# A change to a kernel

A Trainium2 kernel in Tile. Each change is traced through the code before it is run; then its result is given, and at the end why.

## The inputs

From the reference program:

~~~python
D_MODEL = 1024
BATCH = 1
SEQ = 256
DEPTH = 1
CHUNK = 64
CONV_K = 4
GDN_HEADS = D_MODEL // 128
GDN_DK = 128
GDN_DV = 128
GDN_QK = GDN_HEADS * GDN_DK
GDN_V = GDN_HEADS * GDN_DV
GDN_CONV_CH = 2 * GDN_QK + GDN_V
SSD_P = 64
SSD_HEADS = D_MODEL // SSD_P
SSD_G = 2
SSD_N = 128
SSD_INNER = SSD_HEADS * SSD_P
SSD_BC = SSD_G * SSD_N
SSD_CONV_CH = SSD_INNER + 2 * SSD_BC
MIX_WIDTH = GDN_V + SSD_INNER
IN_WIDTH = GDN_CONV_CH + GDN_V + 2 * GDN_HEADS + SSD_INNER + SSD_CONV_CH + SSD_HEADS
N_EXPERTS = 32
TOP_K = 4
D_FF = D_MODEL
SWIGLU_ALPHA = 1.702
SWIGLU_LIMIT = 7.0
EXPERT_BLOCK = 128
EPS = 1e-6
_first_inputs = first_inputs
_narrow_inputs = first_inputs
NSA_HEADS = 8
NSA_KV_GROUPS = 2
NSA_HEADS_PER_GROUP = NSA_HEADS // NSA_KV_GROUPS
NSA_HEAD_DIM = 64
CMP_BLOCK = 32
CMP_STRIDE = 16
CMP_RATIO = CMP_BLOCK // CMP_STRIDE
CMP_HIDDEN = 256
SLC_BLOCK = 64
SLC_TOPK = 16
WINDOW = 512
Q_BLOCK = 128
GLA_HEADS = 4
GLA_KEY_DIM = 64
GLA_VAL_DIM = 128
GLA_RANK = 16
def setup_inputs(seed=0):
    out = dict(first_inputs(seed))
    for name, value in second_inputs(seed + 1).items():
        if name != "x":
            out[name + "_2"] = value
    return out
def setup_inputs(seed=0):
    import zlib
    import numpy as np
    out = dict(_drawn_inputs(seed))
    spreads = {}
    factors = {'ssd_d': 8.0,
     'g_mix_2': 8.0,
     'cmp_pos_k_2': 38.218,
     'cmp_w1_k_2': 4.803,
     'cmp_b1_k_2': 64.0,
     'cmp_w2_k_2': 4.559,
     'cmp_b2_k_2': 64.0,
     'cmp_pos_v_2': 33.275,
     'cmp_b1_v_2': 33.64,
     'cmp_b2_v_2': 33.611,
     'gla_b_a_2': 8.0,
     'gla_norm_g_2': 8.0,
     'g_ffn_2': 5.455,
     'b_grp_2': 64.0,
     'b_exp_2': 24.296,
     'g_final_2': 8.287}
    for name, (base, spread) in spreads.items():
        noise = np.random.default_rng([zlib.crc32(name.encode()), seed]).standard_normal(out[name].shape)
        drawn = base * np.exp(spread * noise) if base else spread * noise
        out[name] = jnp.asarray(drawn.astype(out[name].dtype))
    for name, factor in factors.items():
        out[name] = (out[name] * factor).astype(out[name].dtype)
    return out
~~~

## The kernel

This version passes the check below. Parts that the changes do not touch are left out, as marked.

~~~python
import math
from contextlib import ExitStack
from collections import deque
import numpy as np
import concourse.bass as bass
import concourse.tile as tile
from concourse import mybir
from concourse.bass import ds
from concourse._compat import with_exitstack
F32 = mybir.dt.float32
F32R = mybir.dt.float32r
I32 = mybir.dt.int32
# ... lines 13 to 17 left out
P = 128
T = 256
D = 1024
KD = 8
# ... lines 22 to 32 left out
    same = (row // 64) == (col // 64)
# ... lines 34 to 96 left out
class Stream:
    def __init__(self, nc):
        self.nc = nc
        self.todo, self.live, self.free = deque(), deque(), deque()
        self.held = deque()
# ... lines 102 to 107 left out
    def close(self, pool):
        self.free = deque(f for f in self.free if f[0] is not pool)
        self.out[pool] = sum(f[0] is pool for f in [c[1] for c in self.live] + list(self.held))
# ... lines 111 to 113 left out
        if slot[0] in self.out:
# ... lines 115 to 120 left out
    def add(self, phase, src, shape, parts=None, split=False):
        self.todo.append((phase, src, shape, parts, split))
    def fill(self):
        while self.todo and len(self.live) < self.cap:
            phase, src, shape, parts, split = self.todo[0]
            slot = next((f for f in self.free if phase in f[1]), None)
            if slot is None:
# ... lines 128 to 137 left out
            for i, ps in parts or [(slice(None), src)]:
# ... lines 139 to 148 left out
    def ready(self):
# ... lines 150 to 152 left out
        for i, (v, slot, sp) in enumerate(self.live):
# ... lines 154 to 157 left out
    def _split(self):
        t = self._next(True)
        if t is None:
# ... lines 161 to 185 left out
def run_all(*gens):
    for _ in turns(*gens):
        pass
def turns(*gens):
    gens = list(gens)
    while gens:
        for g in list(gens):
            if next(g, gens) is gens:
# ... lines 194 to 198 left out
def weave(main, *sides):
    due = [0.0] * len(sides)
    for _ in main:
        for i, (g, rate) in enumerate(sides):
            due[i] += rate
            while due[i] >= 1:
                due[i] -= 1
                next(g, None)
def kernel_body(ctx, tc, ins, consts, out):
# ... lines 208 to 213 left out
    ws = Stream(nc)
    def mm(o, l, r, start=True, stop=True):
        return nc.tensor.matmul(o, l, r, start=start, stop=stop)
    def warm(n, ins, src):
        with tc.issue_after(ins.ins):
            pt = bank()
            for _ in range(n):
                mm(pt, C("ident"), src)
    def tt(o, a, b, op=ALU.mult, eng=None):
        (eng or nc.vector).tensor_tensor(o, a, b, op=op)
    def act(o, i, f, **kw):
        nc.scalar.activation(o, i, f, **kw)
# ... lines 226 to 243 left out
    def vectors(st, rows, parts):
# ... lines 245 to 247 left out
        for n, cnt, src in parts:
            SP.dma_start(t[r:r + cnt], (ins[n][0:1] if src is None else src).rearrange("o (r q) -> (o r) q", q=P))
            offs[n] = (no + r, cnt)
            r += cnt
# ... lines 252 to 265 left out
    pA = Sides(tc, "pA", {"a4", "wh", "wl", "vT", "cf", "gb0", "gh", "ssx", "jkx", "ss", "rsv", "rsq", "rs"})
# ... lines 267 to 271 left out
    def split_into(src, hi, lo, eng=None, scale=None):
        if scale is None:
            act(hi, src, AF.Copy)
            tt(lo, src, hi.bitcast(F32), ALU.subtract, eng=eng)
        else:
            act(hi, src, AF.Copy, scale=scale)
            nc.vector.scalar_tensor_tensor(lo, src, scale, hi.bitcast(F32), op0=ALU.mult, op1=ALU.subtract)
    def splitter(pool):
        def f(w):
# ... lines 281 to 283 left out
            for i in range(NSPL):
                c = slice(i * n, (i + 1) * n)
                split_into(w[:, c], hi[:, c], lo[:, c], eng=None if i in k.spd else nc.gpsimd)
            return hi, lo
        return f
    ws.splitter = splitter(pA)
# ... lines 290 to 314 left out
    def row_rms(src, name, pool, jtag="a4", jbufs=None):
        ss = pool.tile([P, 2], F32, tag=name + "ss", name="ss")
        junk = pool.tile([P, D], F32, tag=jtag, bufs=jbufs or NA4, name="junk")
        for t in range(2):
            act(junk, src[:, t], AF.Square, accum_out=ss[:, t:t + 1])
        rs = pool.tile([P, 2], F32, tag=name + "rs", name="rs")
        rstd(rs, ss, 1.0 / D, pool, "rs")
        return rs
    def transpose_mod(dst, src, scale_col, shift_col):
        for kk in range(KD):
            pt = bank()
            for t in range(2):
                nc.tensor.transpose(pt[:, t * P:(t + 1) * P], src[t][:, kk * P:(kk + 1) * P], ident)
            if shift_col is not None:
# ... lines 329 to 339 left out
    def ada_first():
# ... lines 341 to 350 left out
        act(mr, pm, AF.Copy)
# ... lines 352 to 358 left out
    def ada_batch(b):
# ... lines 360 to 364 left out
        for kk in range(KD):
            while not ws.ready():
                yield
            w = ws.get()
            if acc is None:
# ... lines 370 to 386 left out
    for _ in range(NAD):
        next(a0)
# ... lines 389 to 393 left out
    for k2 in range(4):
# ... lines 395 to 398 left out
        act(h32[k2 // 2][:, (k2 % 2) * 2:(k2 % 2) * 2 + 2].rearrange("p a b -> p (a b)"), pt, AF.Copy)
    run_all(a0)
# ... lines 401 to 419 left out
    for n, cnt in (("gdn_a_log", 8), ("ssd_a_log", 16), ("gdn_dt_bias", 8), ("ssd_dt_bias", 16), ("ssd_d", 16)):
        SP.dma_start(rowsA[:, o:o + cnt], ins[n][0:1, :].to_broadcast([P, cnt]))
        ro[n] = rowsA[:, o:o + cnt]
        o += cnt
# ... lines 424 to 426 left out
    for kk in range(KD):
        h = h32[kk // 4][:, kk % 4]
        nc.vector.tensor_scalar(h, h, a1[:, kk:kk + 1], mcol[:, kk:kk + 1], op0=ALU.mult, op1=ALU.add)
        split_into(h, hT[0][:, kk], hT[1][:, kk], eng=nc.gpsimd if kk % 2 else None)
# ... lines 431 to 447 left out
    pB_cm = tc.tile_pool(name="pB", bufs=1, reuse_waits="tile")
    pB = pB_cm.__enter__()
    ps_cm = tc.tile_pool(name="psB", bufs=1, space=PSUM, reuse_waits="tile")
# ... lines 451 to 471 left out
def mixer1(k):
    nc, tc, ws, pA = k.nc, k.tc, k.ws, k.pA
    mm, mm3, tt, act, bank, C, ident = k.mm, k.mm3, k.tt, k.act, k.bank, k.C, k.ident
# ... lines 475 to 520 left out
    tt(es[:, 1], cm[:, 64:96], cm[:, 16:48], ALU.subtract)
# ... lines 522 to 526 left out
    def conv_silu(pj, wc, ct, nct, dst, bias=None):
        y = pA.tile([P, T], F32, tag="cv_y", bufs=2, name="cv_y")
        w = lambda j: wc[:, j * nct + ct:j * nct + ct + 1]
        if bias is None:
            act(y, pj, AF.Copy, scale=w(3))
        else:
            act(y, pj, AF.Identity, scale=w(3), bias=bias)
# ... lines 534 to 588 left out
    def emit(c, pj):
        if c < 8:
            xT = pA.tile([P, T], F32, tag="vT", bufs=2, name="xT")
            conv_silu(pj, cws, c, 12, xT, bias=hb[:, c:c + 1])
            pt = bank()
            for t in range(2):
                nc.tensor.transpose(pt[:, t * P:(t + 1) * P], xT[:, t * P:(t + 1) * P], ident)
                act(xs[t][:, c * P:(c + 1) * P], pt[:, t * P:(t + 1) * P], AF.Copy)
        else:
            conv_silu(pj, cws, c, 12, bc[:, c - 8], bias=hb[:, c:c + 1])
    ada1 = k.ada_batch(1)
    weave(proj_ch(6, emit), (ada1, RA[0]))
    def ssd():
        xdt = [a4(f"xdt{t}") for t in range(2)]
        for t in range(2):
            tt(h3(xdt[t]), h3(xs[t]), dt[:, t, :, None].to_broadcast([P, 16, 64]))
            tt(h3(xs[t]), h3(xs[t]), ro["ssd_d"][:, :, None].to_broadcast([P, 16, 64]), eng=nc.gpsimd)
        xw = a4("xw")
        tt(h3(xw), h3(xdt[0]), es4[:, 1, 0, :, None].to_broadcast([P, 16, 64]), eng=nc.gpsimd)
        yield
        st = a4("st")
        for g in range(2):
# ... lines 611 to 616 left out
            act(st[:, g * 512:(g + 1) * 512], pS, AF.Copy)
# ... lines 618 to 625 left out
        act(e16, C("eye32")[:48, 0:16], AF.Copy)
# ... lines 627 to 630 left out
        act(hl, pt[:48, :T], AF.Copy)
        tt(hl[32:48], pt[32:48, :T], hl[32:48].bitcast(F32), ALU.subtract)
        for g in range(2):
            m = [a4("m") for _ in range(2)]
            for q in range(4):
                pg = bank()
                for i in range(2):
                    h = g * 8 + q * 2 + i
                    mm(pg[:, i * T:(i + 1) * T], e16[:, h:h + 1].to_broadcast([48, P]), hl)
                    for t in range(2):
                        c0 = (q * 2 + i) * P
                        V.scalar_tensor_tensor(m[t][:, c0:c0 + P], pg[:, i * T + t * P:i * T + t * P + P], acum[:, t, h:h + 1],
                                               C("negT"), op0=ALU.subtract, op1=ALU.add)
# ... lines 644 to 671 left out
    def emit_kq(a):
        def f(h, pj):
# ... lines 674 to 676 left out
            for t in range(2):
# ... lines 678 to 680 left out
                if a == 0:
                    act(kd[t][:, h * P:(h + 1) * P], pt[:, t * P:(t + 1) * P], AF.Copy)
# ... lines 683 to 685 left out
    run_all(ada1)
    ys = xs
# ... lines 688 to 697 left out
    def gdn_prep():
        ls = pA.tile([P, 2, 16], F32, name="ls")
        act(ls, ssq, AF.Ln, bias=C("eps"))
# ... lines 701 to 703 left out
        V.scalar_tensor_tensor(rB, ls[:, :, 0:8], -0.5, gam, op0=ALU.mult, op1=ALU.subtract)
# ... lines 705 to 747 left out
        for t in range(2):
            o3 = kd[t].rearrange("p (h d) -> p h d", h=8)
            tt(o3, o3, eK[:, t, :, None].to_broadcast([P, 8, P]), eng=nc.gpsimd)
# ... lines 751 to 772 left out
        for b in (2, 4, 8, 16):
# ... lines 774 to 779 left out
            for hf in range(2):
# ... lines 781 to 783 left out
                tt(Yc[:, H], Yc[:, H], p2[:, :T], ALU.subtract)
# ... lines 785 to 789 left out
        for r in range(4):
            c0 = (r % 2) * 32
            tt(v3(Y)[R4[r], :, c0:c0 + 32], v3(Yc, 32)[R4[r]], b32[R4[r]], eng=nc.gpsimd)
        p1 = bank()
        for c in range(2):
# ... lines 795 to 798 left out
            act(Qc[a], p1[a], AF.Copy)
# ... lines 800 to 812 left out
    def ssd_gate():
        def emit(g, t, pj):
            g2 = twice_silu(pj)
            y = ys[t][:, g * 512:(g + 1) * 512]
            tt(y, y, g2, eng=nc.gpsimd)
            jk = pA.tile([P, 512], F32, tag="t2b", bufs=2, name="jk2")
            act(jk, y, AF.Square, accum_out=ssy[:, t * 2 + g:t * 2 + g + 1])
        yield from proj_wide(2, lambda part, kk, t: hT[part][:, kk, t * P:(t + 1) * P], emit)
# ... lines 821 to 828 left out
    def ssd_cat():
        for c in range(8):
# ... lines 831 to 834 left out
            act(cf, pt[:, :T], AF.Copy, scale=colv("ssd_norm_g")[:, c:c + 1])
# ... lines 836 to 839 left out
    def out_part(i, t, pj):
# ... lines 841 to 843 left out
        tt(x[:, t, sl], x[:, t, sl], d, ALU.add, eng=nc.gpsimd)
    ssd_out = proj_wide(2, lambda part, kk, t: cats[kk // 4][part][:, kk % 4, t * P:(t + 1) * P], out_part)
    vt = []
    def emit_v(h, pj):
# ... lines 848 to 852 left out
        for t in range(2):
            nc.tensor.transpose(pt[:, t * P:(t + 1) * P], vT[:, t * P:(t + 1) * P], ident)
            act(vt[t][:, h * P:(h + 1) * P], pt[:, t * P:(t + 1) * P], AF.Copy)
# ... lines 856 to 858 left out
    run_all(fill)
    S = a4("S")
# ... lines 861 to 871 left out
    def gdn_steps():
        for n in range(4):
# ... lines 874 to 880 left out
            for hg in range(2):
# ... lines 882 to 890 left out
                for h in HG[hg]:
                    V.scalar_tensor_tensor(r[R, ms(h)], pk[R, ms(h)], eA[R, t, h:h + 1], vt[t][R, h * P:(h + 1) * P], op0=ALU.mult, op1=ALU.subtract)
                for h in HG[hg]:
                    act(oq[Rx, ms(h)], pq[Rx, ms(h)], AF.Copy, scale=eC[Rx, t, h:h + 1])
# ... lines 895 to 897 left out
            for hg in range(2):
# ... lines 899 to 902 left out
                act(vn[R], pv[R], AF.Copy, scale=1.0 if n == 0 else -1.0)
# ... lines 904 to 938 left out
    run_all(fill, ada2)
# ... lines 940 to 967 left out
    l = lambda part, kk, t: catg[kk // 4][part][:, kk % 4, t * P:(t + 1) * P]
    run_all(proj_wide(1, l, emit.wide))
    run_all(proj_tok(2, l, lambda i, pj: emit(i + 2, pj)))
# ... lines 971 to 996 left out
def moe1_chunks(ws, ins):
    gu, dn = ins["moe_w_gu"], ins["moe_w_down"]
    for p in range(17):
        if p < 16:
            for kk in range(KD):
                for e in (2 * p, 2 * p + 1):
                    ws.add("B", gu[0, e, kk * P:(kk + 1) * P, :], (2048,))
# ... lines 1004 to 1012 left out
def router_logits(k, pool, add, tile, rw, n):
# ... lines 1014 to 1026 left out
    def turn(i):
# ... lines 1028 to 1033 left out
        for j in range(2):
            xT = tile()
            if j:
                k.act(xT, pt[:, T:], AF.Copy)
# ... lines 1038 to 1044 left out
    def logits(dst, bias):
        lT = tile()
        k.act(lT[:n], pl[:n, :T], AF.Copy)
        ss = pool.tile([P, 2], F32, name="ss")
        nc.vector.tensor_reduce(ss, ssx, axis=AX.X, op=ALU.add)
        k.rstd(k.rs2, ss, 1.0 / D, pool, "rs")
# ... lines 1051 to 1053 left out
        for t in range(2):
            nc.vector.scalar_tensor_tensor(dst[:, t], pt[:, t * P:t * P + n], k.rs2[:, t:t + 1], bias, op0=ALU.mult, op1=ALU.add)
    return emit, logits
def slots_of(k, pool, sel, pos):
    pp = k.bank()
    k.mm(pp[:, 0:64], k.C("strict"), sel.rearrange("p t e -> p (t e)"), stop=False)
    i = k.mm(pp[:, 32:64], k.Cb("ones"), sel[:, 0], start=False)
# ... lines 1061 to 1063 left out
    k.nc.vector.tensor_scalar(off, sel, -1e4, 1e4, op0=ALU.mult, op1=ALU.add)
    k.tt(pos, off, pp[:, :64].rearrange("p (t e) -> p t e", t=2), ALU.add)
def rounds_of(k, pool, sel, S):
    V = k.nc.vector
    E = P // S
    ng = 32 // E
    pp = k.bank()
    k.mm(pp[:, 0:32], k.Cb("ones"), sel[:, 0], stop=False)
    k.mm(pp[:, 0:32], k.Cb("ones"), sel[:, 1], start=False)
    gm = pool.tile([1, 3 * ng], F32, name="gm")
    V.tensor_reduce(gm[:, 0:ng], pp[0:1, 0:32].rearrange("p (g e) -> p g e", e=E), axis=AX.X, op=ALU.max)
    V.memset(gm[:, ng:2 * ng], 0.0)
    for c in range(1, T // S):
        V.scalar_tensor_tensor(gm[:, ng:2 * ng], gm[:, 0:ng], float(S * c), gm[:, ng:2 * ng], op0=ALU.is_gt, op1=ALU.add)
    V.tensor_reduce(gm[:, 2 * ng:2 * ng + 1], gm[:, ng:2 * ng], axis=AX.X, op=ALU.max)
    V.tensor_scalar(gm[:, 2 * ng:2 * ng + 1], gm[:, 2 * ng:2 * ng + 1], 0.0, float(ng), op0=ALU.is_gt, op1=ALU.mult)
    extra = pool.tile([1, ng], I32, name="extra")
    V.tensor_copy(extra, gm[:, ng:2 * ng])
    any_ = pool.tile([1, 1], I32, name="any")
    V.tensor_copy(any_, gm[:, 2 * ng:2 * ng + 1])
    return any_, extra
def down_rows(f):
    return slice(f // 2 * 256 + f % 2, (f // 2 + 1) * 256, 2)
class Moe:
    def __init__(self, k, pool, perm, acol, scol, pos, Gw, gate, F, S):
        self.__dict__.update(locals())
        x = k.x
        self.xo = pool.tile([P, 2, D], F32, name="xo")
        if perm:
            tiles = lambda a: a.rearrange("q t (p d) -> q t d p", d=KD)
        else:
            tiles = lambda a: a.rearrange("q t (d p) -> q t d p", p=P)
# ... lines 1096 to 1102 stand in the diff
        self.bias = None
        self.tick = lambda: None
    def select(self, ne, pos, base=None):
        k, pool, nc, S = self.k, self.pool, self.k.nc, self.S
        sel = pool.tile([P, 2, 4, 64], F32, tag="sel", bufs=1, name="sel").rearrange("p t a b -> p t (a b)")[:, :, :ne * S]
        s4 = sel.rearrange("p t (e s) -> p t e s", s=S)
        sh = [P, 2, ne, S]
        io = self.iota[:, None, None, :].to_broadcast(sh)
        pb = pos[:, :, :, None].to_broadcast(sh)
        for t in range(2):
            if base is None:
                k.tt(s4[:, t], io[:, t], pb[:, t], ALU.is_equal)
            else:
                nc.vector.scalar_tensor_tensor(s4[:, t], io[:, t], base, pb[:, t], op0=ALU.add, op1=ALU.is_equal)
        return sel
    def weigh(self, ne, sel, Gw):
        k, pool, nc, S = self.k, self.pool, self.k.nc, self.S
        s4 = sel.rearrange("p t (e s) -> p t e s", s=S)
        sg = pool.tile([P, 2, 4, 64], F32, tag="g1", bufs=2, name="sg").rearrange("p t a b -> p t (a b)")[:, :, :ne * S]
        for t in range(2):
            k.tt(sg[:, t].rearrange("p (e s) -> p e s", s=S), s4[:, t], Gw[:, t, :, None].to_broadcast([P, ne, S]))
        pt = k.bank()
        nh = ne * S // P
        for h in range(nh):
            for t in range(2):
                nc.tensor.transpose(pt[:, (h * 2 + t) * P:(h * 2 + t + 1) * P], sg[:, t, h * P:(h + 1) * P], k.ident)
        sgT = pool.tile([P, 2, T], F32, tag="sgT", bufs=2, name="sgT")
        k.act(sgT[:, :nh].rearrange("p h t -> p (h t)"), pt[:, :nh * T], AF.Copy)
        return sgT
    def over_rms(self, dst, sel):
        k = self.k
        k.act(dst[:, 0], sel[:, 0], AF.Copy, scale=k.rs2[:, 0:1])
        k.nc.vector.tensor_scalar(dst[:, 1], sel[:, 1], k.rs2[:, 1:2], None, op0=ALU.mult)
        return dst
    def gather(self, xe, rs, c0, n):
        k = self.k
        c = slice(c0, c0 + n)
        for d in range(KD):
            if n == P or d % 2 == 0:
                pg = k.bank()
            o = pg[:, d % 2 * T:d % 2 * T + n]
            for t in range(2):
                k.mm(o, self.src2[:, t, d], rs[:, t, c], start=(t == 0), stop=(t == 1))
            if self.scol is not None:
                k.act(xe[:, d, c], o, AF.Identity, scale=self.acol[:, d:d + 1], bias=self.scol[:, d:d + 1])
            else:
                k.act(xe[:, d, c], o, AF.Copy, scale=self.acol[:, d:d + 1])
            yield
    def xe_tile(self):
        return self.pool.tile([P, KD, T], F32, tag="xe", bufs=1, name="xe")
    def two_groups(self, q):
        ne = 2 * self.E
        es = slice(q * ne, (q + 1) * ne)
# ... lines 1156 to 1170 stand in the diff
                    for e in range(self.E):
                        k.mm(gu[j][S * e:S * e + S], xe[:, kk, x0 + S * e:x0 + S * e + S], w.gu(kk, j, e),
                             start=(kk == 0), stop=(oh is None and kk == KD - 1))
            w.step_done()
            self.tick()
        if oh is not None:
            for j in range(nj):
                r = slice(j // 2 * 64, j // 2 * 64 + 64)
                k.mm(gu[j], oh[r], self.bias[r, j % 2 * 512:j % 2 * 512 + 512], start=False)
        return gu
    def transposes(self, a):
        k = self.k
        nf = self.F // P
        aT = self.pool.tile([P, nf, P], F32, tag="aT", bufs=2, name="aT")
        for h in range(nf // 4):
            pt = k.bank()
            for i in range(4):
                f = h * 4 + i
                k.nc.tensor.transpose(pt[:, i * P:(i + 1) * P], a[:, down_rows(f)], k.ident)
            dst = aT[:, h * 4:h * 4 + 4].rearrange("p f s -> p (f s)")
            if h == 0:
                k.act(dst, pt, AF.Copy)
            else:
                k.nc.vector.tensor_copy(dst, pt)
        return aT
# ... lines 1196 to 1206 left out
        ys = self.pool.tile([P, 2, 512], F32, tag="ys", bufs=1, name="ys")
# ... lines 1208 to 1210 left out
    def scale_out(self, o, y, n):
        if self.gate is None:
            self.k.act(o, y, AF.Copy)
        else:
            self.k.tt(o, y, self.gate[:, n * 512:(n + 1) * 512])
    def down_last(self, aT, w, sgT, after):
        k, S = self.k, self.S
        nf = self.F // P
        ys = self.pool.tile([P, 2, 512], F32, tag="ys", bufs=1, name="ys")
        for n in range(2):
            y = k.bank("y", 2)
            for f0 in range(0, nf, w.lfs):
                w.lstep()
                for f in range(f0, f0 + w.lfs):
                    for e in range(self.E):
                        i = k.mm(y[S * e:S * e + S], aT[:, f, S * e:S * e + S], w.ldn(f, e), start=(f == 0), stop=(f == nf - 1))
                w.lstep_done()
                if WARM4[S == 32] and (n == 0 or f < nf - 1):
                    k.warm(WARM4[S == 32], i, k.ca[:, 0:512])
            self.scale_out(ys[:, n], y, n)
            self.combine(ys, sgT, (n,))
            after(n)
    def combine(self, ys, sgT, ns=(0, 1)):
        k = self.k
        for n in ns:
            for t in range(2):
                pc = k.bank()
# ... lines 1238 to 1260 stand in the diff
            if p == self.ng:
                self.down_last(prev[0], w, prev[1], after)
                return
            if prev is not None:
                ys = self.down(prev[0], w)
            if p < self.ng:
                aT = self.transposes(a)
            if prev is not None:
                self.combine(ys, prev[1])
            hook(p)
            prev = (aT, sgT[:, p % 2])
            if more:
                sgT = sgT2
    def rest(self, cnt, w):
        k, nc, tc, pool, S, E, ng = self.k, self.k.nc, self.k.tc, self.pool, self.S, self.E, self.ng
        any_, extra = cnt
        base = pool.tile([P, 1], F32, name="base")
        r_any = nc.values_load(any_, min_val=0, max_val=ng)
        with tc.For_i(0, r_any, 1) as g:
            nc.vector.memset(base, float(S))
            r = nc.values_load(extra[0:1, ds(g, 1)], min_val=0, max_val=T // S)
            with tc.For_i(0, r, 1):
                pd = pool.tile([P, 2, E], F32, tag="pd", bufs=1, name="pd")
                nc.vector.tensor_copy(pd, self.pos[:, :, ds(g * E, E)])
                gd = pool.tile([P, 2, E], F32, tag="gd", bufs=1, name="gd")
                nc.vector.tensor_copy(gd, self.Gw[:, :, ds(g * E, E)])
                sel = self.select(E, pd, base)
                xe = pool.tile([P, 1024], F32, tag="a", name="xr").rearrange("p (k n) -> p k n", k=KD)
                sgT = self.weigh(E, sel, gd)
                run_all(self.gather(xe, self.over_rms(sel, sel), 0, P))
                w.group = g
                gu = self.gate_up(xe, 0, w, self.onehot(g) if self.bias is not None else None)
                aT = self.transposes(self.act_fn(gu))
                self.combine(self.down(aT, w), sgT[:, 0])
                nc.vector.tensor_scalar(base, base, float(S), None, op0=ALU.add)
class Ring1:
    def __init__(self, ws):
        self.ws = ws
    def blocks(self, nj):
        return [([kk], range(nj)) for kk in range(KD)]
    def step(self):
        self.t = [self.ws.get() for _ in range(2)]
    def gu(self, kk, j, e):
        return self.t[e][:, j * 512:(j + 1) * 512]
    def step_done(self):
        self.ws.done(2)
    fs = 2
    def dstep(self):
        self.t = [self.ws.get() for _ in range(2)]
    def dn(self, f, n, e):
        c0 = f % 2 * 1024 + n * 512
        return self.t[e][:, c0:c0 + 512]
    def dstep_done(self):
        self.ws.done(2)
    lfs = 2
    def lstep(self):
        self.t = self.ws.get()
    def ldn(self, f, e):
        return self.t[:, 2 * e + f % 2]
    def lstep_done(self):
        self.ws.done()
class Load1:
    def __init__(self, k, pool, ins):
        self.k, self.pool, self.gu_w, self.dn_w = k, pool, ins["moe_w_gu"], ins["moe_w_down"]
    def load(self, src):
        self.t = self.pool.tile([P, 2, 512], F32, tag="ys", bufs=1, name="wr")
        self.k.nc.sync.dma_start(self.t, src.rearrange("e p n -> p e n"))
    def gu(self, kk, j, e):
        if e == 0:
            self.load(self.gu_w[0, ds(self.group * 2, 2), kk * P:(kk + 1) * P, j * 512:(j + 1) * 512])
        return self.t[:, e]
    def dn(self, f, n, e):
        if e == 0:
            self.load(self.dn_w[0, ds(self.group * 2, 2), down_rows(f), n * 512:(n + 1) * 512])
        return self.t[:, e]
    fs = 1
    def blocks(self, nj):
        return [([kk], range(nj)) for kk in range(KD)]
    def step(self):
        pass
    step_done = dstep = dstep_done = step
def onehot1(m):
    def f(p):
        oh = m.pool.tile([P, P], F32R, tag="oh", bufs=2, name="oh")
        for e in range(2):
            src = m.eye[:, 2 * p + e:2 * p + e + 1] if isinstance(p, int) else m.eye[:, ds(p * 2 + e, 1)]
            m.k.nc.vector.tensor_copy(oh[:, e * 64:(e + 1) * 64], src.to_broadcast([P, 64]))
        return oh
    return f
def act1(m):
    def f(gu):
        k, V, pool = m.k, m.k.nc.vector, m.pool
        a = pool.tile([P, 1024], F32, tag="a", name="a")
        for j in range(2):
            g = pool.tile([P, 512], F32, tag="g1", bufs=2, name="g")
            V.tensor_scalar(g, gu[j], 7.0, None, op0=ALU.min)
            k.act(g, g, AF.Silu, scale=1.702)
            u = pool.tile([P, 512], F32, tag="u1", name="u")
            V.tensor_scalar(u, gu[2 + j], 7.0, -7.0, op0=ALU.min, op1=ALU.max)
            V.scalar_tensor_tensor(a[:, j * 512:(j + 1) * 512], u, 1.0, g, op0=ALU.add, op1=ALU.mult)
        return a
    return f
def block1_moe(k, pool, more):
    nc, ins, ws, mm, tt, act, C = k.nc, k.ins, k.ws, k.mm, k.tt, k.act, k.C
    V, x = nc.vector, k.x
    lg = k.lg
    bsrc = pool.tile([P, 1024], F32, tag="a", name="bsrc")
    for i in range(4):
# ... lines 1369 to 1376 stand in the diff
    mr = pool.tile([P, 2, 32], F32, name="mr")
    G = pool.tile([P, 2, 32], F32, name="G")
    gs = pool.tile([P, 2], F32, name="gs")
    for t in range(2):
        V.max(t8[:, t], lg[:, t])
    V.tensor_scalar(nm, t8[:, :, 0], -1.0, None, op0=ALU.mult)
    V.memset(t8[:, :, 4:8], -3.0e38)
    for t in range(2):
        V.match_replace(mr[:, t], t8[:, t], lg[:, t], -2.0e38)
        act(G[:, t], lg[:, t], AF.Exp, bias=nm[:, t:t + 1])
    sel = pool.tile([P, 2, 32], F32, name="selm")
    V.tensor_scalar(sel, mr, -2.0e38, None, op0=ALU.is_equal)
    pos = pool.tile([P, 2, 32], F32, name="pos")
    slots_of(k, pool, sel, pos)
    tt(G, G, sel)
    V.tensor_reduce(gs, G, axis=AX.X, op=ALU.add)
    V.reciprocal(gs, gs)
    tt(G, G, gs[:, :, None].to_broadcast([P, 2, 32]))
    Gw = pool.tile([P, 2, 32], F32, name="Gw")
    V.tensor_scalar(Gw, G, 1.0 / 1.702, None, op0=ALU.mult)
    m = Moe(k, pool, False, k.a2, k.mcol[:, 16:24], pos, Gw, k.gb[1], 1024, 64)
# ... lines 1398 to 1403 stand in the diff
        if p == SWAP1:
            assert ws.closed(k.ring1)
            k.ring1_cm.__exit__(None, None, None)
            k.p2_cm = k.tc.tile_pool(name="p2", bufs=1, reuse_waits="tile", side="right")
            k.p2 = k.p2_cm.__enter__()
            tmp = lambda sh, n, dt=F32: pool.tile(sh, dt, tag="a" if sh[1:] == [1024] else n, name=n)
            k.loads2 = mixer2_loads(k, k.p2, tmp)
            m.tick = lambda: next(k.loads2, None)
        if p == BIAS1:
            bd = pool.tile([32, 1024], F32, tag="a", name="bd")
            nc.sync.dma_start(bd, ins["moe_b_down"][0])
            pt = k.bank()
            for t in range(2):
                nc.tensor.transpose(pt[:32, t * P:(t + 1) * P], G[:, t], k.ident)
            GT = pool.tile([32, T], F32, name="GT")
            V.tensor_copy(GT, pt[:32, :T])
            for t in range(2):
                for n in range(2):
                    pb = k.bank()
                    sl = slice(n * 512, (n + 1) * 512)
                    mm(pb, GT[:, t * P:(t + 1) * P], bd[:, sl])
# ... lines 1425 to 1432 stand in the diff
    def cols(w, c0, n):
        for c in range(c0, c0 + n, 256):
            ws.add("C", w[:, c:c + 256].rearrange("(k p) n -> p k n", p=P), (8, 256), split=True)
    def wide(w, c):
        for r in (0, 512):
            ws.add("C", w[r:r + 512, c:c + 512].rearrange("(k p) n -> p k n", p=P), (4, 512), split=True)
    cols(w, 768, 512)
    wide(w, 0)
    cols(w, 512, 256)
    gla = [w[:, c:c + 256].rearrange("(k p) n -> p k n", p=P) for c in (1304, 1560)]
    gla += [w[r:r + 512, 1816:2328].rearrange("(k p) n -> p k n", p=P) for r in (0, 512)]
    for i in range(4):
        ws.add("C", gla[i], (8, 256) if i < 2 else (4, 512), split=True)
        ws.add("C", ins[f"cmp_w1_{'kv'[i // 2]}_2"][0, (i % 2) * 1024:(i % 2 + 1) * 1024, :].rearrange("(k p) n -> p k n", p=P), (8, 256))
    cols(w, 2344, 2560)
    wn, wg = ins["w_proj_nsa_2"][0], ins["w_proj_gla_2"][0]
    for c in (0, 512):
        ws.add("C", None, (4, 512), [(slice(64 * g, 64 * g + 64), wn[256 * g:256 * g + 256, c:c + 512].rearrange("(j d) n -> d j n", d=64)) for g in range(2)], split=True)
    for c in (0, 512):
        ws.add("C", wg[:, c:c + 512].rearrange("(k p) n -> p k n", p=P), (4, 512), split=True)
    wide(ins["w_out_2"][0], 0)
    cols(ins["w_out_2"][0], 512, 512)
def mixer2_loads(k, p2, tmp):
    nc, ins, tt, act, C = k.nc, k.ins, k.tt, k.act, k.C
    V, Q = nc.vector, nc.sync
# ... lines 1458 to 1483 left out
    for n, cnt in (("g_mix_2", 8), ("g_ffn_2", 8), ("gla_norm_g_2", 4), ("cmp_b1_k_2", 2), ("cmp_b1_v_2", 2)):
        Q.dma_start(sb[r:r + cnt], ins[n].rearrange("o (r q) -> (o r) q", q=P))
        yield
        c.off[n] = (r, cnt)
        r += cnt
# ... lines 1489 to 1522 left out
    k.split_into(wsm, *c.wsm, eng=nc.gpsimd)
# ... lines 1524 to 1528 left out
    c.gu = p2.tile([P, KD], F32, name="gu")
    tt(c.gu, c.col[:, 0:8], c.col[:, 56:64])
# ... lines 1531 to 1539 left out
    V.tensor_scalar(kq, kq, 12582912.0, None, op0=ALU.subtract)
# ... lines 1541 to 1552 left out
    act(c.cos, ang, AF.Sin, scale=-1.0, bias=C("halfpi"))
# ... lines 1554 to 1556 left out
def mixer2(k, pool):
    nc, ins, ws, mm, mm3, tt, act, bank, C = k.nc, k.ins, k.ws, k.mm, k.mm3, k.tt, k.act, k.bank, k.C
# ... lines 1559 to 1564 left out
    ws.splitter = k.splitter(pool)
# ... lines 1566 to 1573 left out
    for n in range(2):
        sl = slice(n * 512, n * 512 + 512)
        for t in range(2):
            act(xf[t], x[:, t, sl], AF.Square, accum_out=s12[:, 0, t, n:n + 1])
            tt(xf[t], x[:, t, sl], c2.fg[:, sl], eng=None if n else nc.gpsimd)
# ... lines 1579 to 1587 left out
    k.rstd(r12, ss.rearrange("p a t -> p (a t)"), 1.0 / D, pool, "rs", eps=(EPS, 0.0))
# ... lines 1589 to 1592 left out
    uT = lambda part, kk: uh[part][kk // 4][:, kk % 4]
    for kk in range(KD):
# ... lines 1595 to 1597 left out
        split_into(pt[:, :T], uT(0, kk), uT(1, kk), scale=c2.gu[:, kk:kk + 1])
# ... lines 1599 to 1616 left out
    def proj_tok(n, emit, l=None):
        l = l or (lambda part, kk, t: uT(part, kk)[:, t * P:(t + 1) * P])
# ... lines 1619 to 1645 left out
    act(al[0:16], pa[0:16, :T], AF.Copy)
# ... lines 1647 to 1654 left out
    def gla_decay():
# ... lines 1656 to 1659 left out
        V.scalar_tensor_tensor(la, pl.rearrange("p (t d) -> p t d", t=2), -1.0, c2.ba[:, None, :].to_broadcast([P, 2, 256]), op0=ALU.mult, op1=ALU.subtract)
# ... lines 1661 to 1663 left out
        for j in range(2):
# ... lines 1665 to 1669 left out
            act(bT[:, j], pb[:, :T], AF.Copy, scale=-1.0 / 16.0)
        yield
    def rope(dst, src, ti, sc=None):
        n = src.shape[0]
        nh = src.shape[1]
# ... lines 1675 to 1677 left out
        a, b = src[:, :, 0:32], src[:, :, 32:64]
# ... lines 1679 to 1682 left out
        tt(dst[:, :, 0:32], t1, t2, ALU.subtract)
# ... lines 1684 to 1690 left out
    def emit_kv(b, pj):
        p3 = pj.rearrange("p (t n) -> p t n", t=2)
        act(vsw[:, b], p3[:, :, 128:256], AF.Copy)
# ... lines 1694 to 1698 left out
        act(kT[:, b], pt[:, :T], AF.Copy)
# ... lines 1700 to 1705 left out
    def emit_q(_, t, pj):
# ... lines 1707 to 1711 left out
        act(qT[:, :, t * P:(t + 1) * P], pt.rearrange("p (j q) -> p j q", j=4), AF.Copy)
    kc = tl([P, 2, 256], "p2", 4, "kc")
    def emit_c(i, pj):
        act(kc, pj.rearrange("p (t n) -> p t n", t=2), AF.Copy)
    u = lambda part, kk, t: uT(part, kk)[:, t * P:(t + 1) * P]
# ... lines 1717 to 1719 left out
    def compress():
# ... lines 1721 to 1729 left out
        for i, n in enumerate(("k", "v")):
            for g in range(2):
                src = pft[:, (i * 2 + g) * P:(i * 2 + g + 1) * P].rearrange("p (n m) -> p m n", m=8)
                for hf in range(2):
                    ms = slice(hf * 8, hf * 8 + 8)
                    tt(fl[:, i, ms, g * 15:g * 15 + 15], src[:, :, hf:hf + 15], colb(f"cmp_pos_{n}_2")[:, ms, None].to_broadcast([P, 8, 15]), ALU.add)
        yield
        ph = bank()
        for i in range(2):
            for hf in range(2):
                while not ws.ready():
# ... lines 1741 to 1748 left out
        for i in range(2):
            act(hs[i], ph[:, i * 256:(i + 1) * 256], AF.Copy)
# ... lines 1751 to 1786 left out
    def attention():
        onT.extend(tl([P, 4, T], "a4", NC4, "onT", dt=F32R) for _ in range(2))
        for t in range(2):
# ... lines 1790 to 1801 left out
            tt(sc, sc, st[:, 0, :, None].to_broadcast([P, 8, 15]), ALU.subtract)
# ... lines 1803 to 1813 left out
            act(pT, pt[:120, :P], AF.Copy)
# ... lines 1815 to 1820 left out
            for b in range(2):
                sm = tl([P, 8], "sm", 2)
                pT = [[tl([P, 4, P], "p2", 4) for _ in range(nt)] for _ in range(2)]
                for hh in range(0, 4, per):
# ... lines 1825 to 1830 left out
                    for g in range(2):
# ... lines 1832 to 1838 left out
                        for i in range(per):
                            act(s3[:, i], s3[:, i], AF.Exp, bias=mx[:, i:i + 1], accum_out=sm[:, h0 + i:h0 + i + 1])
# ... lines 1841 to 1843 left out
                        tt(s3, s3, sh[:, :, None].to_broadcast([P, per, nk]), eng=nc.gpsimd)
                        yield
                    for g in range(2):
# ... lines 1847 to 1850 left out
                        for kt in range(nt):
                            dst = pT[g][kt][:, hh:hh + per].rearrange("p h q -> p (h q)")
                            src = pt[:, kt * per * P:(kt + 1) * per * P]
                            if kt:
                                V.tensor_copy(dst, src)
                            else:
                                act(dst, src, AF.Copy)
# ... lines 1858 to 1864 left out
            act(onT[0][:, :, tq], po.rearrange("p (j q) -> p j q", j=4), AF.Copy)
            tt(onT[1][:, :, tq], po.rearrange("p (j q) -> p j q", j=4), onT[0][:, :, tq].bitcast(F32), ALU.subtract)
# ... lines 1867 to 1870 left out
    def emit_gqk(i, pj):
        act((qg, kg)[i].rearrange("p j t -> p (j t)"), pj, AF.Copy, scale=(0.125, 1.0)[i])
    def emit_gv(_, t, pj):
        act(gv[t], pj, AF.Copy)
    og = [tl([P, 512], name=f"og{t}") for t in range(2)]
    def gla():
        at = [tl([P, 4, P], "at", 3) for _ in range(2)]
# ... lines 1878 to 1880 left out
        for m in (128, 64, 32, 16, 8, 4, 2, 1, 0):
            if m:
# ... lines 1883 to 1887 left out
                for j in range(2):
                    tt(zz[:, j, :, 0], ref[:, j], bb[:, j, :, 0], ALU.subtract)
                    tt(zz[:, j, :, 1], bb[:, j, :, 1], ref[:, j], ALU.subtract)
# ... lines 1891 to 1893 left out
                for j in range(2):
                    tt(zz[:, j, :, 0], zz[:, j, :, 0], kb[:, j, :, 0], eng=nc.gpsimd)
# ... lines 1896 to 1962 left out
    run_all(side, side2)
# ... lines 1964 to 1978 left out
    run_all(proj_ch(2, emit_a, nk=4, rhs=lambda part, kk: onT[part][:, kk]))
    run_all(proj_ch(2, emit_b, nk=4, rhs=lambda part, kk: glT[part][:, kk]))
# ... lines 1981 to 1983 left out
    l = lambda part, kk, t: mx[kk // 4][part][:, kk % 4, t * P:(t + 1) * P]
    run_all(proj_wide(1, l, emit.wide))
    run_all(proj_tok(2, lambda i, pj: emit(i + 2, pj), l))
# ... lines 1987 to 2003 left out
class Ring2:
    def __init__(self, ws):
        self.ws = ws
    def blocks(self, nj):
        return [(range(4 * h, 4 * h + 4), [j]) for h in range(2) for j in range(nj)]
    def step(self):
        self.t = [self.ws.get() for _ in range(4)]
    def gu(self, kk, j, e):
        return self.t[e][:, kk % 4 * 512:(kk % 4 + 1) * 512]
    def step_done(self):
        self.ws.done(4)
    fs = 2
    def dstep(self):
        self.t = [self.ws.get() for _ in range(4)]
    def dn(self, f, n, e):
        c0 = f % 2 * 1024 + n * 512
        return self.t[e][:, c0:c0 + 512]
    def dstep_done(self):
        self.ws.done(4)
    lfs = 1
    def lstep(self):
        self.t = self.ws.get()
    def ldn(self, f, e):
        return self.t[:, e]
    def lstep_done(self):
        self.ws.done()
class Load2:
    def __init__(self, k, pool, ins):
        self.k, self.pool = k, pool
        self.w = (ins["w_gate_2"], ins["w_up_2"])
        self.dn_w = ins["w_down_2"]
    def load(self, src):
        self.t = self.pool.tile([P, 2, 512], F32, tag="ys", bufs=1, name="wr")
        self.k.nc.sync.dma_start(self.t, src.rearrange("e p n -> p e n"))
    def gu(self, kk, j, e):
        if e % 2 == 0:
            self.load(self.w[j][0, ds(self.group * 4 + e, 2), kk::KD, :])
        return self.t[:, e % 2]
    def dn(self, f, n, e):
        if e % 2 == 0:
            self.load(self.dn_w[0, ds(self.group * 4 + e, 2), down_rows(f), n * 512:(n + 1) * 512])
        return self.t[:, e % 2]
    fs = 1
    def blocks(self, nj):
        return [([kk], range(nj)) for kk in range(KD)]
    def step(self):
        pass
    step_done = dstep = dstep_done = step
def act2(m):
    def f(gu):
# ... lines 2054 to 2056 left out
        k.act(g, gu[0], AF.Silu)
        k.tt(a, g, gu[1])
        return a
    return f
def block2_moe(k, pool, more):
    nc, ins, mm, tt, act, C = k.nc, k.ins, k.mm, k.tt, k.act, k.C
# ... lines 2063 to 2072 left out
    tt(pg[:, :, 0:4], g8[:, :, 0:4], t8[:, :, 0:1].to_broadcast([P, 2, 4]), ALU.subtract)
# ... lines 2074 to 2093 left out
    for t in range(2):
        V.match_replace(mr[:, t], t8[:, t], le[:, t], -2.0e38)
        act(G[:, t], le[:, t], AF.Exp, bias=nm[:, t:t + 1])
    sel = pool.tile([P, 2, 32], F32, name="selm")
    V.tensor_scalar(sel, mr, -2.0e38, None, op0=ALU.is_equal)
    tt(G, G, sel)
    gs = pool.tile([P, 2], F32, name="gs")
    V.tensor_reduce(gs, G, axis=AX.X, op=ALU.add)
    tt(gs, gs, pg[:, :, 4])
    V.reciprocal(gs, gs)
    tt(G, G, gs[:, :, None].to_broadcast([P, 2, 32]))
    pos = pool.tile([P, 2, 32], F32, name="pos")
    slots_of(k, pool, sel, pos)
    m = Moe(k, pool, True, k.gcp, None, pos, G, None, 512, 32)
    m.act_fn = act2(m)
    gf = k.gb[1]
    def hook(p):
        if p == 1:
            nc.sync.dma_start(gf, ins["g_final_2"][None, :].to_broadcast([P, D]))
    ss = pool.tile([P, 2, 2], F32, name="ss")
    xg = []
    def after(n):
        if n == 0:
            xg.append(m.xe_tile().rearrange("p a b -> p (a b)").rearrange("p (t d) -> p t d", t=2))
        sl = slice(n * 512, (n + 1) * 512)
# ... lines 2119 to 2127 stand in the diff
    k.rstd(rs, s2, 1.0 / D, pool, "rs")
    o = k.out.rearrange("(t p) d -> p t d", p=P)
    for n in range(2):
        sl = slice(n * 512, (n + 1) * 512)
        for t in range(2):
            if t:
                act(xg[0][:, t, sl], xg[0][:, t, sl], AF.Copy, scale=rs[:, t:t + 1])
            else:
                V.tensor_scalar(xg[0][:, t, sl], xg[0][:, t, sl], rs[:, t:t + 1], None, op0=ALU.mult)
            nc.sync.dma_start(o[:, t, sl], xg[0][:, t, sl])
def softplus(k, dst, src, pool, tags=("sp_e", "sp_u", "sp_z", "sp_d"), bufs=(1, 1, 1, 1)):
    nc, tt, act = k.nc, k.tt, k.act
    V = nc.vector
    sh = list(src.shape)
    e = pool.tile(sh, F32, tag=tags[0], bufs=bufs[0], name="sp_e")
    u = pool.tile(sh, F32, tag=tags[1], bufs=bufs[1], name="sp_u")
    z = pool.tile(sh, F32, tag=tags[2], bufs=bufs[2], name="sp_z")
    V.scalar_tensor_tensor(e, src, -1.0, src, op0=ALU.mult, op1=ALU.min)
    act(e, e, AF.Exp)
    V.tensor_scalar(u, e, 1.0, None, op0=ALU.add)
    act(z, u, AF.Ln)
    d = pool.tile(sh, F32, tag=tags[3], bufs=bufs[3], name="sp_d")
    V.tensor_scalar(d, u, 1.0, None, op0=ALU.is_equal)
    tt(z, z, d, ALU.add)
    V.scalar_tensor_tensor(u, u, -1.0, d, op0=ALU.add, op1=ALU.add)
# ... lines 2153 to 2155 left out
    V.scalar_tensor_tensor(dst, src, 0.0, z, op0=ALU.max, op1=ALU.add)
# ... lines 2157 to 2195 left out
    arrays, ins, consts = {}, {}, {}
# ... lines 2197 to 2209 left out
~~~

## The check

Each version is built for the chip and then run in the instruction-level simulator with its race detector on. The run must end, and the outputs must be finite and agree with the reference within bounds. A version can fail by a data race, a semaphore race, a deadlock, NaN or inf, wrong values, a read of memory that it has not written, or a refusal by the build. The simulator fills memory that was never written with NaN and refuses most reads of bytes that still belong to an earlier tile. Tile gives a tile its slot at its first write; tiles of one tag take their slots in the order in which the code first writes them, while other ready work may be reordered; a deadlock over slots is found when the kernel is built.

## Change 1, to the kernel above

~~~diff
--- before.py
+++ after.py
@@ -1096,7 +1096,7 @@
         src = tiles(x)
         self.src2 = self.xo.rearrange("q t (d p) -> q t d p", p=P)
         for t in range(2):
-            k.nc.gpsimd.tensor_copy(self.src2[:, t], src[:, t])
+            k.act(self.src2[:, t], src[:, t], AF.Copy)
         self.E = P // S
         self.ng = 32 // self.E
         self.iota = k.C("iota64")[:, :S]
@@ -1156,15 +1156,11 @@
         sel = self.select(ne, self.pos[:, :, es])
         sgT = self.weigh(ne, sel, self.Gw[:, :, es])
         return self.over_rms(sel, sel), sgT
-    def gate_up(self, xe, x0, w, oh, pre=None):
+    def gate_up(self, xe, x0, w, oh):
         k, S = self.k, self.S
         nj = 2 * self.F // 512
         gu = [k.bank("gu", 4) for _ in range(nj)]
-        ready = 0
         for kks, js in w.blocks(nj):
-            while pre and ready <= kks[-1]:
-                next(pre)
-                ready += 1
             w.step()
             for kk in kks:
                 for j in js:
@@ -1238,23 +1234,23 @@
                 k.last = k.mm(pc, sgT[:, t * P:(t + 1) * P], ys[:, n])
                 sl = slice(n * 512, (n + 1) * 512)
                 k.tt(k.x[:, t, sl], k.x[:, t, sl], pc, ALU.add)
-    def run(self, w, hook, after=lambda n: None):
+    def begin(self):
         ne = 2 * self.E
         sel = self.select(ne, self.pos[:, :, :ne])
         rs = self.over_rms(self.pool.tile([P, 2, T], F32, tag="g1", bufs=2, name="selr"), sel)
         xe = self.xe_tile()
-        pre = self.gather(xe, rs, 0, P)
-        sgT = prev = None
+        run_all(self.gather(xe, rs, 0, 2 * P))
+        return xe, self.weigh(ne, sel, self.Gw[:, :, :ne])
+    def run(self, w, hook, first, after=lambda n: None):
+        xe, sgT = first
+        prev = None
         for p in range(self.ng + 1):
             more = p % 2 == 1 and p < self.ng - 1
             if more:
                 rs, sgT2 = self.two_groups(p // 2 + 1)
             if p < self.ng:
-                gu = self.gate_up(xe, (p % 2) * P, w, self.onehot(p) if self.bias is not None else None, None if p else pre)
+                gu = self.gate_up(xe, (p % 2) * P, w, self.onehot(p) if self.bias is not None else None)
                 a = self.act_fn(gu)
-                if p == 0:
-                    run_all(pre, self.gather(xe, rs, P, P))
-                    sgT = self.weigh(ne, sel, self.Gw[:, :, :ne])
             if more:
                 xe = self.xe_tile()
                 run_all(self.gather(xe, rs, 0, 2 * P))
@@ -1369,8 +1365,11 @@
         nc.sync.dma_start(bsrc[32 * i:32 * i + 32], ins["moe_b_gu"][0, :, i // 2 * 1024:i // 2 * 1024 + 1024])
     bgu = pool.tile([P, 1024], F32R, name="bgu")
     act(bgu, bsrc, AF.Copy)
-    for r in (slice(32, 64), slice(96, 128)):
-        tt(bgu[r], bsrc[r], bgu[r].bitcast(F32), ALU.subtract, eng=nc.gpsimd)
+    def second_part():
+        for r in (slice(32, 64), slice(96, 128)):
+            tt(bgu[r], bsrc[r], bgu[r].bitcast(F32), ALU.subtract)
+            yield
+    part = second_part()
     more()
     t8 = pool.tile([P, 2, 8], F32, name="t8")
     nm = pool.tile([P, 2], F32, name="nm")
@@ -1398,6 +1397,7 @@
     m.bias = bgu
     m.eye = C("eye32")
     m.onehot, m.act_fn = onehot1(m), act1(m)
+    m.tick = lambda: next(part, None)
     def hook(p):
         if p == SWAP1 - 3:
             ws.close(k.ring1)
@@ -1425,8 +1425,10 @@
                     d = pool.tile([P, 512], F32, tag="g1", bufs=2, name="d")
                     tt(d, pb, k.gb[1][:, sl])
                     tt(x[:, t, sl], x[:, t, sl], d, ALU.add)
-    m.rest(rounds_of(k, pool, sel, 64), Load1(k, pool, ins))
-    m.run(Ring1(ws), hook)
+    cnt = rounds_of(k, pool, sel, 64)
+    first = m.begin()
+    m.rest(cnt, Load1(k, pool, ins))
+    m.run(Ring1(ws), hook, first)
     run_all(k.loads2)
 def mixer2_chunks(ws, ins):
     w = ins["w_in_2"][0]
@@ -2119,9 +2121,11 @@
         for t in range(2):
             act(pool.tile([P, 512], F32, tag="g1", bufs=2, name="jk"), x[:, t, sl], AF.Square, accum_out=ss[:, t, n:n + 1])
             tt(xg[0][:, t, sl], x[:, t, sl], gf[:, sl], eng=None if n else nc.gpsimd)
-    m.rest(rounds_of(k, pool, sel, 32), Load2(k, pool, ins))
+    cnt = rounds_of(k, pool, sel, 32)
+    first = m.begin()
+    m.rest(cnt, Load2(k, pool, ins))
     more()
-    m.run(Ring2(k.ws), hook, after)
+    m.run(Ring2(k.ws), hook, first, after)
     s2 = pool.tile([P, 2], F32, name="s2")
     rs = pool.tile([P, 2], F32, name="rs")
     tt(s2, ss[:, :, 0], ss[:, :, 1], ALU.add)
~~~

### Trace

1. Hunks in order.
 - Moe init: the copy of `x` into `xo` moves from the Pool engine to ScalarE.
 - `gate_up`: `pre` and `ready` go. It uses PSUM tag "gu", 4 banks.
 - `run` splits into `begin` and `run`. SBUF tags touched in `begin`: "sel" (1), "g1" (2), "xe" (1), "sgT" (2).
 - `block1_moe`: the subtraction on `bgu` rows 32:64 and 96:128 becomes the generator `second_part`, on VectorE. It reads `bsrc`, tag "a".
 - `m.tick` now steps that generator.
 - Block 1 call site: `rounds_of`, `begin`, `rest`, `run`.
 - Block 2 call site: the same, with `more()` between `rest` and `run`.

2. The copy `k.act(self.src2[:, t], src[:, t], AF.Copy)`. Each operand is [128, 8, 128] fp32 in SBUF. For `perm` the source has a step of 8 elements on its last dimension, and the partitions stay on dim 0. ScalarE may read and write SBUF, and its access patterns take this many dimensions. `xo` is fully written for t = 0 and 1 before `gather` reads `self.src2[:, t, d]`. This closes.

3. Does moving the gather ahead of `rest` change what it reads? `rest` ends in `combine`, which adds into `k.x`. The gather reads `src2`, a copy in `xo` made at construction, so neither order sees the additions. In block 2, `x` is likewise copied before either call. Closed by `k.mm(o, self.src2[:, t, d], rs[:, t, c], ...)`.

4. `begin` for block 1: E = 2, ne = 4, S = 64, so `sel` covers 256 columns. For block 2: E = 4, ne = 8, S = 32, also 256 columns. `gather(xe, rs, 0, 256)` opens a bank at even d and uses `d % 2 * T`, so two 256-column results fill one 512-column bank. Each pair of matmuls is a complete group before the next group starts in that bank. The later groups of `run` already gather with exactly these arguments. All of `xe[:, 0:8, 0:256]` is written.

5. Slots that live across `rest`. `sel` of `begin` has its last read in `weigh`, before `rest` asks for the single "sel" slot. "g1" holds `selr` and `sg`, both finished by the end of `begin`. `sgT` of `begin` stays live in one of two slots. `rest` uses one `sgT` per trip, and the other slot serves it.
 At p = 1, `two_groups(1)` needs a second `sgT`, and the slot used by `rest` is finished. At p = 3 the first `sgT` has had its last read in `combine` at p = 2. "xe" is not touched by `rest`, whose `xr` has tag "a". It is replaced at p = 1 after `gate_up` with x0 = 128. No cycle arises here.

6. In `gate_up`, the removed `next(pre)` calls produced xe for kk just in time. Now `begin` has produced all eight before the first `w.step()`. Nothing reads an unwritten xe.

7. When does `second_part` run? `m.tick = lambda: next(part, None)` is set before both `m.rest(...)` and `m.run(...)`. `gate_up` calls `self.tick()` after every block. The first traced call to `gate_up` is the one in `rest`, reached under `with tc.For_i(0, r_any, 1) as g:` and `with tc.For_i(0, r, 1):`. `Load1.blocks` gives 8 blocks.
 - Tick 1 traces the subtraction on rows 32:64.
 - Tick 2 traces rows 96:128.
 - Tick 3 ends the generator.
 Python traces the loop body once, so both instructions sit inside two runtime loops. The eight ticks of `run` at p = 0 then find an exhausted generator and add nothing.

8. Values, if such a kernel builds. With `r_any` = 0 the body never runs. Rows 32:64 and 96:128 of `bgu` then keep the rounded value that `act(bgu, bsrc, AF.Copy)` put there, rather than the remainder. The bias matmul `k.mm(gu[j], oh[r], self.bias[r, ...])` spans 64 rows, so it adds the rounded bias twice if `eye32` repeats per 32 rows, as the hi and lo rows require. With two inner trips the second turns the remainder back into about the full value. Only exactly one inner trip in total gives the right bias. The routing counts are data and cannot be formed here.

9. Lifetime of `bsrc`. It is `pool.tile([P, 1024], F32, tag="a", name="bsrc")`. Formerly its last reads stood right after its load, before any other "a" tile. Now they stand inside the loop body. Before them in that same body comes `xe = pool.tile([P, 1024], F32, tag="a", name="xr")`, first written by the first `gather` activation. The body therefore needs an "a" slot while `bsrc` still has readers in it.

10. Could the subtractions simply be scheduled ahead of the write to `xr`? In straight-line code they are ready: they need only `bsrc` and `bgu`. Here they belong to a loop body and read a tile allocated outside it. A further trip reads `bsrc` again, so its bytes cannot be given up before both loops have ended. `xr` is first written inside those loops. With one "a" slot, `xr` waits for the release of `bsrc`, the release waits for the loops, and the loops contain `xr`. Reordering within the body does not break that cycle.

11. How many slots has "a"? No "a" tile printed passes `bufs`, so the pool's default decides, and the line opening that pool is left out. The pools whose opening is printed (`pB`, `psB`, `p2`) all say `bufs=1`. In `act1`, tiles that need two slots say so (`g1`, `bufs=2`), while `a` and `u1` say nothing. `xo`, 8 KiB, also relies on the default. One slot is the likelier reading. With two slots `xr` takes the second, `a` follows it after `gate_up`, the build succeeds, and step 8 applies.

12. Remaining places. `tt(...)` on VectorE with rows 32:64 or 96:128 has both inputs starting in the same quadrant, so the two-quadrant hazard does not arise. `hook` replaces `m.tick` only at `SWAP1`, after `part` is exhausted. In block 2 `m.tick` stays a no-op and `bias` is None. `xg` takes the "xe" slot in `after(0)`, after the last `gate_up`. `cnt` is written before `rest` loads it.

13. Weighing. The tick wiring is the fault: deferred setup code is traced into the overflow loops of `rest`. Two consequences follow. The slot cycle on tag "a" would be met first, at build, and does not depend on the data. It rests on the pool having one "a" slot, which the printed pools suggest but do not prove. If there are two slots, the gate and up bias is wrong unless exactly one overflow round runs. The forecast is the build-time deadlock, with wrong values as the runner-up.

Verdict before the run: it deadlocks (chance of passing: 4 in 100).

### Result

The version deadlocked.

~~~text
DeadlockException: Deadlock detected!
Tile wr_4725 (needed by I-4726, InstDMACopy from kernel.py::1323) is waiting for a slot of tag 'ys' of pool 'pB' (bufs=1); all of that tag's slots are held by wr_4721.
Tile xr_4671 (needed by I-4685, InstActivation from kernel.py::225) is waiting for a slot of tag 'a' of pool 'pB' (bufs=1); all of that tag's slots are held by bsrc_4502.
Tile ps_g_4690 (needed by I-4691, InstMatmult from kernel.py::216) is waiting for a slot of tag 'g' of pool 'psB' (bufs=2); all of that tag's slots are held by ps_g_4682, ps_g_4686.
If the tiles on a line above must be live at the same time, raise bufs= for their tag or give some of them another tag.
  line 2210, in kernel: with _tile.TileContext(nc) as tc, ExitStack() as ctx:
~~~

## Trying a fix

Steps 7, 9 and 10 found it: xr_4671 (I-4685) waits for tag 'a' of pB, bufs=1, held by bsrc_4502. The wr and ps_g lines follow. A repair must drain `part` before `rest`, which also uses `bgu`; arming the tick after `rest` would leave both faults.

~~~diff
--- before.py
+++ after.py
@@ -1398,5 +1398,4 @@
     m.eye = C("eye32")
     m.onehot, m.act_fn = onehot1(m), act1(m)
-    m.tick = lambda: next(part, None)
     def hook(p):
         if p == SWAP1 - 3:
@@ -1428,4 +1427,5 @@
     cnt = rounds_of(k, pool, sel, 64)
     first = m.begin()
+    run_all(part)
     m.rest(cnt, Load1(k, pool, ins))
     m.run(Ring1(ws), hook, first)
~~~

Both subtractions now stand once, on VectorE, behind `begin` and ahead of the overflow loops. `bsrc` then gives up its 'a' slot before `xr` asks for it, and `rest` and `run` both see the finished remainders in `bgu`. No tile is added. The remaining risk is a second fault hidden so far: the first `sgT` and `xe` stay live across the loops. With two 'sgT' slots and no 'xe' user in `rest`, that looks sound. Chance of passing: 88 in 100.

The patched version passed the check.

The pass confirms that draining `part` before `rest` removes the deadlock. It does not test the alternative of arming the tick after `rest`, and the patched version was not run on a chip. The patch cures the fault for the check. It keeps the VectorE subtractions and the early `begin`, and gives up spreading them over the `gate_up` ticks. Block 2 has no such generator, so no printed place needs the same repair.

## Why change 1 failed

A tile's slot is free only after its last reader, and where a tile written before a runtime loop is read in that loop, the reader belongs to every trip. The slot can then be given up only when the loops end, so a tile of the same one-slot tag first written in those loops cannot get it. The message names the holders; this reason comes from the code. Before the change both subtractions stood with the other read of `bsrc`, right after its load and outside any loop.

On a chip. The build stops while the instructions are being ordered, so no program exists and nothing reaches a chip.

The trace in hindsight. Steps 7, 9 and 10 decided it and hold. Step 11 is wrong that the line opening the pool is left out. The message names the pool `pB`, and `pB_cm = tc.tile_pool(name="pB", bufs=1, reuse_waits="tile")` is printed; only the call that hands the pool to `block1_moe` is not. Its conclusion of one "a" slot was right, and the message confirms it with `bufs=1`. Step 8's wrong bias was not run, and its doubling rests on the layout of `eye32`, which is not printed. The patched version does not have that fault, since `run_all(part)` performs each subtraction once before `rest`.

To carry over. When set-up code is deferred into a generator stepped by a callback, find the first place where that callback is traced. If it lies inside a runtime loop, check whether the deferred reads hold, until the loop ends, a slot of a tag that the loop body needs for a tile of its own, and whether the work may be repeated or skipped.
